# A change to a kernel

A Trainium2 kernel in raw Bass. Each change is traced through the code before it is run; then its result is given, and at the end why.

## The inputs

From the reference program:

~~~python
D_MODEL = 1024
BATCH = 1
SEQ = 256
DEPTH = 1
EPS = 1e-5
NEG_INF = -1e30
A_HEADS = 8
A_HEAD_DIM = 64
A_WIDTH = A_HEADS * A_HEAD_DIM
A_PATTERNS = ((128, 1), (512, 4), (2048, 16))
A_QBLOCK = 64
B_HEADS = 8
B_NOPE = 64
B_ROPE = 32
B_V = 64
B_WIDTH = B_HEADS * B_V
Q_LORA = 256
KV_LORA = 128
ROPE_THETA = 10000.0
B_QBLOCK = 128
OFF_QA = 0
OFF_KA = OFF_QA + A_WIDTH
OFF_VA = OFF_KA + A_WIDTH
OFF_CQ = OFF_VA + A_WIDTH
OFF_CKV = OFF_CQ + Q_LORA
OFF_KR = OFF_CKV + KV_LORA
OFF_GA = OFF_KR + B_ROPE
OFF_GB = OFF_GA + D_MODEL
IN_COLS = OFF_GB + D_MODEL
N_EXPERTS = 32
TOP_K = 4
D_EXPERT = D_MODEL
SWIGLU_LIMIT = 7.0
SWIGLU_ALPHA = 1.702
MOE_BLOCK = 256
kernel_name = "hybrid_dilated_mla_moe_encoder"
_drawn_inputs = setup_inputs
def setup_inputs(seed: int = 0) -> dict:
    key = jax.random.key(seed)
    ks = jax.random.split(key, 20)
    n = jax.random.normal
    f = jnp.float32
    return {
        "x": n(ks[0], (BATCH, SEQ, D_MODEL), f),
        "norm1_g": 1.0 + 0.02 * n(ks[1], (DEPTH, D_MODEL), f),
        "w_in": n(ks[2], (DEPTH, D_MODEL, IN_COLS), f) * D_MODEL ** -0.5,
        "q_a_norm_g": 1.0 + 0.02 * n(ks[3], (DEPTH, Q_LORA), f),
        "kv_a_norm_g": 1.0 + 0.02 * n(ks[4], (DEPTH, KV_LORA), f),
        "w_uq": n(ks[5], (DEPTH, Q_LORA, B_HEADS, B_NOPE + B_ROPE), f) * Q_LORA ** -0.5,
        "w_uk": n(ks[6], (DEPTH, KV_LORA, B_HEADS, B_NOPE), f) * KV_LORA ** -0.5,
        "w_uv": n(ks[7], (DEPTH, KV_LORA, B_HEADS, B_V), f) * KV_LORA ** -0.5,
        "w_a_out": n(ks[8], (DEPTH, A_WIDTH, D_MODEL), f) * A_WIDTH ** -0.5,
        "w_b_out": n(ks[9], (DEPTH, B_WIDTH, D_MODEL), f) * B_WIDTH ** -0.5,
        "w_o": n(ks[10], (DEPTH, D_MODEL, D_MODEL), f) * D_MODEL ** -0.5,
        "norm2_g": 1.0 + 0.02 * n(ks[11], (DEPTH, D_MODEL), f),
        "w_router": n(ks[12], (DEPTH, D_MODEL, N_EXPERTS), f) * D_MODEL ** -0.5,
        "b_router": 0.01 * n(ks[13], (DEPTH, N_EXPERTS), f),
        "w_gate_up": n(ks[14], (DEPTH, N_EXPERTS, D_MODEL, 2 * D_EXPERT), f) * D_MODEL ** -0.5,
        "b_gate_up": 0.02 * n(ks[15], (DEPTH, N_EXPERTS, 2 * D_EXPERT), f),
        "w_down": n(ks[16], (DEPTH, N_EXPERTS, D_EXPERT, D_MODEL), f) * D_EXPERT ** -0.5,
        "b_down": 0.02 * n(ks[17], (DEPTH, N_EXPERTS, D_MODEL), f),
        "final_g": 1.0 + 0.02 * n(ks[18], (D_MODEL,), f),
    }
def setup_inputs(seed=0):
    import zlib
    import numpy as np
    out = dict(_drawn_inputs(seed))
    spreads = {}
    factors = {'q_a_norm_g': 8.0,
     'kv_a_norm_g': 5.21,
     'b_gate_up': 5.153,
     'b_down': 24.136,
     'final_g': 24.584,
     'norm2_g': 3.252,
     'b_router': 4.075}
    for name, (base, spread) in spreads.items():
        noise = np.random.default_rng([zlib.crc32(name.encode()), seed]).standard_normal(out[name].shape)
        drawn = base * np.exp(spread * noise) if base else spread * noise
        out[name] = __import__('jax').numpy.asarray(drawn.astype(out[name].dtype))
    for name, factor in factors.items():
        out[name] = (out[name] * factor).astype(out[name].dtype)
    return out
~~~

## The kernel

This version passes the check below. Parts that the changes do not touch are left out, as marked.

~~~python
import math
from contextlib import ExitStack
import numpy as np
import concourse.bass as bass
from concourse import mybir
F32 = mybir.dt.float32
I32 = mybir.dt.int32
ALU = mybir.AluOpType
ACT = mybir.ActivationFunctionType
AX_X = mybir.AxisListType.X
P = 128
D = 1024
SEQ = 256
TT = SEQ // P
KT = D // P
# ... lines 16 to 18 left out
AW = HEADS * HD
NOPE, ROPE = 64, 32
# ... lines 21 to 23 left out
OFF_LATENT = 3 * AW
OFF_GATES = OFF_LATENT + LATENT
SCALE_A = HD ** -0.5
SCALE_B = QK_B ** -0.5
# ... lines 28 to 30 left out
E = 32
TOP = 4
F = D
LIMIT, ALPHA = 7.0, 1.702
CAP = 64
ROUNDS = SEQ // CAP
BANK = 512
SLOT = 2048
RING = 24
LATE = 16
FRONT = [("latent", 2), ("qk", 4), ("v", 2), ("uq", 1), ("uk", 1), ("uv", 1), ("gates", 8), ("out", 4), ("wo", 4)]
FIRST = {}
for _name, _n in FRONT:
    FIRST[_name] = sum(n for _, n in FRONT[:len(FIRST)])
N_FRONT = sum(n for _, n in FRONT)
UP_SLOTS = KT
DOWN_SLOTS = KT // 2
PER_EXPERT = UP_SLOTS + DOWN_SLOTS
PAIR = RING // PER_EXPERT
SPAN = 4
TURNS = E // PAIR
UNROLL = 2 * PAIR
def constants():
# ... lines 54 to 60 left out
    slot = np.arange(CAP)
    slots = np.tile(slot, (P, 1))
    before = (p[:, None] < p[None, :]).astype(np.float32)
    ones = np.ones((P, P))
# ... lines 65 to 69 left out
    parts = {"ident": ident, "slots": slots, "fold": fold, "cos": rope_cos, "sin": rope_sin, "before": before,
             "ones": ones, "dist": dist, "log_count": log_count}
    at, place = 0, {}
    for name, a in parts.items():
        place[name] = (at, a.shape[1])
        at += a.shape[1]
    return np.concatenate([a.astype(np.float32) for a in parts.values()], 1), place
def rows_of(w, per):
    k, n = w.shape[0] // P, w.shape[1]
    return w.reshape(k // per, per, P, n).transpose(0, 2, 1, 3).reshape(k // per, P, per * n)
def pack_front(w_in, w_uq, w_uk, w_uv, w_a_out, w_b_out, w_o):
    slots = list(rows_of(w_in[:, OFF_LATENT:OFF_GATES], 4)) + list(rows_of(w_in[:, 0:2 * AW], 2))
    slots += list(rows_of(w_in[:, 2 * AW:3 * AW], 4))
    slots += list(rows_of(w_uq.reshape(Q_RANK, -1), 2)) + [w_uk.reshape(KV_RANK, -1), w_uv.reshape(KV_RANK, -1)]
    for g in range(8):
        slots += list(rows_of(w_in[:, OFF_GATES + g * 2 * P:OFF_GATES + (g + 1) * 2 * P], KT))
# ... lines 86 to 92 stand in the diff
    return packed
def pack_experts(w_gate_up, w_down):
    ups = w_gate_up.reshape(E, KT // SPAN, SPAN, P, 2 * F).transpose(0, 1, 3, 2, 4).reshape(-1, P, SPAN * SLOT)
    downs = w_down.reshape(E, KT, P, D).transpose(0, 2, 1, 3).reshape(-1, P, SPAN * SLOT)
    return np.ascontiguousarray(ups), np.ascontiguousarray(downs)
def build(nc, x, norm1_g, q_a_norm_g, kv_a_norm_g, norm2_g, w_router, b_router, b_gate_up, b_down, final_g,
          front_slots, up_units, down_units, table, out):
    place = constants()[1]
    table_width = sum(n for _, n in place.values())
    fixed_width, front_width = place["cos"][0], place["dist"][0]
    with ExitStack() as ctx:
# ... lines 104 to 115 left out
        sums = sb("sums", [P, 16])
# ... lines 117 to 119 left out
        places = sb("places", [P, TT, ROUNDS * E])
# ... lines 121 to 135 left out
        scrap = held(0, TT, D)
        xrow = view("x", 0, TT, D)
# ... lines 138 to 149 left out
        gateT = view("g", 0, 2 * KT, SEQ)
        x2T = view("g", 2048, KT, SEQ)
# ... lines 152 to 166 left out
        pick = held(5120, TT, 2 * CAP)
# ... lines 168 to 173 left out
        router_w = held(3456, KT, E)
        router_b = held(3712, E)
        part_rows = held(3744, TT, P)
        logits, struck = (held(4096 + n * TT * (E + TOP), TT, E + TOP) for n in range(2))
        best, strike = (held(4240 + n * TT * 8, TT, 8) for n in range(2))
        chosen, expo = (held(4272 + n * TT * E, TT, E) for n in range(2))
# ... lines 180 to 187 left out
        slots, before, ones, fold = (cst(n) for n in ("slots", "before", "ones", "fold"))
        ps = ctx.enter_context(nc.psum_tensor("ps", [P, 8, BANK], F32))
        GATE, UP, Y, MIX = 4, 5, 6, 7
# ... lines 191 to 194 left out
        opened = sem("sums_opened")
        loaded = [sem(f"slot_loaded{s}") for s in range(RING)]
        grouped = [sem(f"group_loaded{g}") for g in range(RING // SPAN)]
        freed = sem("ring_freed")
        squares, power, ms = sem("squares"), sem("power"), sem("mean_squares")
# ... lines 200 to 208 left out
        s_done, max_ready, dve_step = sem("scores_done"), sem("max_ready"), sem("dve_step")
# ... lines 210 to 214 left out
        wo_done = sem("wo_done")
        x2_ready, x2_sq, h2_ready = sem("x2_ready"), sem("x2_squares"), sem("h2_ready")
        x2T_ps, x2T_v, x2T_a = sem("x2T_ps"), sem("x2T_vector"), sem("x2T_scalar")
        router_ready = sem("router_ready")
        part_done, part_ready, logit_done, top_ready, expo_ready = sem("part_done"), sem("part_ready"), sem("logit_done"), sem("top_ready"), sem("expo_ready")
        chosen_ready, rout_ready, count_done = sem("chosen_ready"), sem("rout_ready"), sem("count_done")
        first_gates, first_ps, down_bias_in = sem("first_gates"), sem("first_ps"), sem("down_bias_loaded")
        over_ready, moe_zero = sem("over_ready"), sem("moe_zero")
        pick_ready, gated_ready, gathered, gathered_low, xT_ready, xT_high = (sem(n) for n in ("pick_ready", "gated_ready", "gathered", "gathered_low", "xT_ready", "xT_high"))
        gT_done, gT_ready, up_done, clamped, sig_ready = (sem(n) for n in ("gatedT_done", "gatedT_ready", "up_done", "clamped", "sig_ready"))
        act_ready, actT_done, actT_ready, y_ready = (sem(n) for n in ("act_ready", "actT_done", "actT_ready", "y_ready"))
# ... lines 226 to 238 left out
        def slot(n, *shape):
            return shaped(ring[:, n % LATE, 0:int(np.prod(shape))], *shape)
        def front_loads(at):
            return len(range(at, N_FRONT, LATE)) if at < LATE else 0
        def through(name):
            return FIRST[name] + dict(FRONT)[name]
        def homes(pair, high):
            if pair % 2:
                return xT[:, 2:4] if high else xT[:, 0:2]
            return xT[:, 1:4:2] if high else xT[:, 0:3:2]
# ... lines 249 to 252 left out
        def _(sp):
# ... lines 254 to 259 left out
            for t in range(TT):
                sp.dma_start(xrow[:, t:t + 1, :], x_rows[:, t:t + 1, :]).then_inc(s_x[t], 16)
            with nc.allow_non_contiguous_dma(reason="norm weights as columns, 1k words"):
                sp.dma_start(g1[:, :], norm1_g[0].rearrange("(k p) -> p k", p=P)).then_inc(s_g1, 16)
            for n, (dst, src) in enumerate(front):
                if n >= LATE:
                    sp.wait_ge(freed, n - LATE + 1)
                sp.dma_start(dst, src).then_inc(loaded[n % LATE], 16)
# ... lines 268 to 272 left out
            def expert_load(i, at):
                g, part = divmod(at, SPAN)
                sp.dma_start(ring[:, at:at + 1, :], unit(i, g)[:, :, part * SLOT:(part + 1) * SLOT]).then_inc(loaded[at], 16)
            def after_front(ats):
                for at in ats:
                    sp.wait_ge(freed, max(range(at, N_FRONT, LATE)) + 1)
                    expert_load(0, at)
            after_front(range(11, 16))
            after_front(range(0, 2))
            sp.wait_ge(s_done, 2 * HEADS)
            for at in (16, 17):
                expert_load(0, at)
            after_front(range(2, 3))
            sp.wait_ge(pv_done, HEADS)
            for at in (18, 19):
                expert_load(0, at)
            after_front(range(3, 7))
            sp.wait_ge(ab_done, KT)
            expert_load(0, 20)
            after_front(range(7, 11))
# ... lines 293 to 307 stand in the diff
                    group_load(i, g)
            for at in range(RING):
                fine_load(TURNS - 1, at)
            sp.wait_ge(freed, N_FRONT + (TURNS - 1) * RING + PER_EXPERT + 1)
            sp.dma_start(gf, final_g.rearrange("(a d) -> a d", a=1).to_broadcast([P, D])).then_inc(s_gf, 16)
            sp.wait_ge(freed, N_FRONT + E * PER_EXPERT)
            sp.wait_ge(over_ready, 1)
            any_over = sp.value_load(over[0:1, ROUNDS * E:ROUNDS * E + 1])
            with sp.If(any_over > 0):
                done = sp.alloc_register("over_done_sp")
                sp.reg_mov(done, 0)
                with sp.Fori(1, ROUNDS) as r:
                    with sp.Fori(0, E) as e:
                        need = sp.value_load(over[0:1, bass.ds(r * E + e, 1)])
                        with sp.If(need > 0):
# ... lines 323 to 325 left out
                            sp.wait_ge(scattered, k + 1)
                            for j in range(UP_SLOTS // SPAN):
                                sp.dma_start(ring[:, SPAN * j:SPAN * (j + 1), :], up_rows[:, bass.ds(row + j, 1), :]).then_inc(v_loaded, 16)
                            for j in range(DOWN_SLOTS // SPAN):
                                at = UP_SLOTS + SPAN * j
                                sp.dma_start(ring[:, at:at + SPAN, :], down_rows[:, bass.ds(low + j, 1), :]).then_inc(v_loaded, 16)
# ... lines 332 to 335 left out
        def _(pool):
            pool.memset(eps[:, :], -0.5).then_inc(zeroed, 1)
            pool.wait_ge(zeroed, 1)
            for t in range(TT):
                pool.wait_ge(ms, t + 1)
                pool.tensor_tensor(sums[:, 2 + t:3 + t], sums[:, 2 + t:3 + t], eps[:, 0:1], ALU.pow).then_inc(power, 1)
# ... lines 342 to 344 left out
            pool.tensor_tensor(sums[:, 8:12], sums[:, 8:12], eps[:, 0:4], ALU.pow).then_inc(power, 1)
            steps = 0
            def turn(rows, a, b, heads):
                nonlocal steps
                half = ROPE // 2
# ... lines 350 to 353 left out
                pool.tensor_tensor(a, rows, c, ALU.mult).then_inc(pool_step, 1)
                pool.tensor_tensor(b, rows, s, ALU.mult).then_inc(pool_step, 1)
# ... lines 356 to 369 left out
            for k in range(HEADS):
                if k >= 2:
                    pool.wait_ge(max_ready, k - 1)
                pool.tensor_scalar(bias_a[:, k % 2, :], dist, -2.0 ** (-8.0 * (k + 1) / HEADS), None, ALU.mult).then_inc(pool_step, 1)
                steps += 1
                pool.wait_ge(pool_step, steps)
                pool.tensor_tensor(bias_a[:, k % 2, :], bias_a[:, k % 2, :], log_count, ALU.add).then_inc(biased, 1)
# ... lines 377 to 383 left out
            for n in range(2 * TT):
                t = n % TT
                pool.wait_ge(ms, 4 + n)
                pool.tensor_tensor(sums[:, 2 + t:3 + t], sums[:, 2 + t:3 + t], eps[:, 0:1], ALU.pow).then_inc(power, 1)
# ... lines 388 to 390 left out
        def _(act):
            act.dma_start(ident, table[:, 0:P]).then_inc(s_ident, 16)
            for t in range(TT):
                act.wait_ge(s_x[t], 16)
                act.activation(scrap[:, t, 0:BANK], xrow[:, t, 0:BANK], ACT.Square, scale=D ** -0.5,
                               accum_out=sums[:, 12 + 2 * t:13 + 2 * t]).then_inc(squares, 1)
            act.wait_ge(s_g1, 16)
            act.wait_ge(squares, TT)
            for j in (2, 3):
                act.wait_ge(hT_ps, j + 1)
                for k in range(2):
                    last = act.activation(hT[:, 2 * j + k, :], ps[:, j, k * SEQ:(k + 1) * SEQ], ACT.Copy,
                                          scale=g1[:, 2 * j + k:2 * j + k + 1])
# ... lines 404 to 411 left out
            act.dma_start(router_w, w_router[0].rearrange("(k p) e -> p k e", p=P)).then_inc(s_mid, 16)
            act.dma_start(router_b, b_router[0:1, :].to_broadcast([P, E])).then_inc(s_mid, 16)
            for t in range(TT):
                act.wait_ge(freed, through("latent"))
                act.activation(cn[:, t, 0:Q_RANK], ps[:, 4 + t, 0:Q_RANK], ACT.Square, accum_out=sums[:, 4 + t:5 + t])
                act.activation(cn[:, t, Q_RANK:], ps[:, 4 + t, Q_RANK:Q_RANK + KV_RANK], ACT.Square,
                               accum_out=sums[:, 6 + t:7 + t]).then_inc(lat_sq, 1)
            act.wait_ge(freed, through("qk"))
# ... lines 420 to 423 left out
            def exps(k):
                act.wait_ge(max_ready, k + 1)
                for t in range(TT):
                    src, scale = (probs[:, k % 2, t, :], 1.0) if k < HEADS else (ps[:, k % 2, t * SEQ:(t + 1) * SEQ], SCALE_B)
                    last = act.activation(probs[:, k % 2, t, :], src, ACT.Exp, bias=soft[:, k % 2, t:t + 1], scale=scale,
                                          accum_out=soft[:, k % 2, 2 + t:3 + t])
# ... lines 430 to 435 left out
            act.wait_ge(freed, through("v"))
# ... lines 437 to 439 left out
            for p in range(HEADS // 2):
# ... lines 441 to 445 left out
                if p < 2:
                    act.wait_ge(*((uq_half, 1), (freed, through("uq")))[p])
                    act.activation(qb[:, p, 0:5 * QK_B], ps[:, 6, 0:5 * QK_B], ACT.Copy)
                    act.activation(qb[:, p, 5 * QK_B:], ps[:, 7, 0:3 * QK_B], ACT.Copy).then_inc(qb_ready, 1)
                else:
                    act.wait_ge(freed, through(("uk", "uv")[p - 2]))
# ... lines 452 to 462 left out
            act.dma_start(xrow[:, :, :], x_rows).then_inc(s_xagain, 16)
            exps(HEADS)
            exps(HEADS + 1)
            for k in range(HEADS, 2 * HEADS):
                take_probsT(k)
                if k + 2 < 2 * HEADS:
                    exps(k + 2)
            for q in range(4):
                act.dma_start(up_bias[q * E:(q + 1) * E, :], b_gate_up[0][:, q * BANK:(q + 1) * BANK]).then_inc(s_bias, 16)
            act.dma_start(g2, norm2_g[0:1, :].to_broadcast([P, D])).then_inc(s_bias, 16)
            act.wait_ge(cleared, 2)
            for n in range(2):
                act.dma_start(y_e[n * CAP:n * CAP + E, :], b_down[0][:, n * BANK:(n + 1) * BANK]).then_inc(down_bias_in, 16)
# ... lines 476 to 488 stand in the diff
                act.wait_ge(top_ready, t + 1)
                last = act.activation(expo[:, t, :], logits[:, t, 0:E], ACT.Exp, bias=sums[:, 12 + t:13 + t])
            last.then_inc(expo_ready, 1)
            act.activation(warm[:, 1:2], eps[:, 0:1], ACT.Sigmoid)
            def take_gatedT(b, bank=MIX):
                return act.activation(gatedT[:, b].rearrange("p a b -> p (a b)"), ps[:, bank, 0:TT * P], ACT.Copy)
            def take_xT(pair, high, bank=UP):
# ... lines 496 to 504 stand in the diff
                    act.wait_ge(gT_done, e + 1)
                    take_gatedT(u % 2).then_inc(gT_ready, 1)
                    act.wait_ge(clamped, e + 1)
                    act.activation(sig, gate_c, ACT.Sigmoid, scale=ALPHA).then_inc(sig_ready, 1)
                    if not (isinstance(i, int) and e >= E - PAIR):
                        act.wait_ge(gathered, e + 2)
                        take_xT(u // PAIR + 1, u % PAIR).then_inc(xT_ready, 1)
                    act.wait_ge(freed, i * (UNROLL * PER_EXPERT) + (N_FRONT + (u + 1) * PER_EXPERT))
                    act.activation(y_e, ps[:, Y, :], ACT.Copy).then_inc(y_ready, 1)
            with act.Fori(0, E // UNROLL - 1) as i:
                experts(i)
            experts(E // UNROLL - 1)
            act.wait_ge(over_ready, 1)
            any_over = act.value_load(over[0:1, ROUNDS * E:ROUNDS * E + 1])
            with act.If(any_over > 0):
                done = act.alloc_register("over_done_act")
                act.reg_mov(done, 0)
                with act.Fori(1, ROUNDS) as r:
                    with act.Fori(0, E) as e:
                        need = act.value_load(over[0:1, bass.ds(r * E + e, 1)])
                        with act.If(need > 0):
                            k = act.snap(done)
                            act.wait_ge(v_gathered, k + 1)
                            act.activation(xT_over, ps[:, MIX, :].rearrange("p (k s) -> p k s", k=KT), ACT.Copy).then_inc(v_xT, 1)
                            act.wait_ge(v_gTd, k + 1)
                            take_gatedT(0).then_inc(v_gT, 1)
                            act.wait_ge(v_cl, k + 1)
                            act.activation(sig, gate_c, ACT.Sigmoid, scale=ALPHA).then_inc(v_sig, 1)
                            act.wait_ge(v_yd, k + 1)
                            act.activation(y_e, ps[:, Y, :], ACT.Copy).then_inc(v_y, 1)
# ... lines 535 to 538 left out
            for t in range(TT):
                for n in range(2):
                    act.wait_ge(*((first_banks, 1), (first_banks, 2), (first_banks, 3), (scattered, 1))[2 * t + n])
                    act.activation(h2[:, t, n * BANK:(n + 1) * BANK], ps[:, 2 * t + n, :], ACT.Square, scale=D ** -0.5,
                                   accum_out=sums[:, 4 + 2 * t + n:5 + 2 * t + n]).then_inc(fin_sq, 1)
            for m in range(2 * TT):
                t, a = m // 2, m % 2 * BANK
                act.wait_ge(fin_ready, m + 1)
                act.dma_start(out_rows[:, t:t + 1, a:a + BANK], final[:, t:t + 1, a:a + BANK]).then_inc(s_out, 16)
            act.wait_ge(s_out, 16 * 2 * TT)
        @block.vector
        def _(dve):
            step = [0]
            def step_wait():
                dve.wait_ge(dve_step, step[0])
            def stepped(ins):
                ins.then_inc(dve_step, 1)
                step[0] += 1
            for t in range(TT):
# ... lines 558 to 560 left out
                step_wait()
                dve.wait_ge(squares, t + 1)
                dve.scalar_tensor_tensor(out=sums[:, 2 + t:3 + t], in0=sums[:, 12 + 2 * t:13 + 2 * t], scalar=EPS,
                                         in1=sums[:, 13 + 2 * t:14 + 2 * t], op0=ALU.add, op1=ALU.add).then_inc(ms, 1)
                dve.wait_ge(power, t + 1)
                dve.tensor_scalar(xs[:, t, :], xrow[:, t, :], sums[:, 2 + t:3 + t], None, ALU.mult).then_inc(xs_ready, 1)
            dve.wait_ge(s_g1, 16)
            for j in (0, 1):
                dve.wait_ge(hT_ps, j + 1)
                dve.tensor_tensor(hT[:, 2 * j:2 * j + 2, :], ps[:, j, :].rearrange("p (a b) -> p a b", a=2),
                                  g1[:, 2 * j:2 * j + 2].unsqueeze(2).to_broadcast([P, 2, SEQ]), ALU.mult).then_inc(hT_v, 1)
            dve.wait_ge(lat_sq, TT)
            stepped(dve.tensor_scalar(sums[:, 8:10], sums[:, 4:6], 1.0 / Q_RANK, EPS, ALU.mult, ALU.add))
            dve.tensor_scalar(sums[:, 10:12], sums[:, 6:8], 1.0 / KV_RANK, EPS, ALU.mult, ALU.add).then_inc(ms, 1)
# ... lines 575 to 577 left out
            dve.wait_ge(power, 3)
# ... lines 579 to 582 left out
            dve.wait_ge(freed, through("qk"))
# ... lines 584 to 593 left out
            dve.tensor_scalar(cT[:, 2, :], ps[:, 5, 0:SEQ], gkv[:, 0:1], None, ALU.mult).then_inc(cT_ready, 1)
            def maxes(k):
                dve.wait_ge(s_done, k + 1)
                b = k % 2
                if k < HEADS:
                    dve.wait_ge(biased, k + 1)
                    for t in range(TT):
                        at = P * (TT - 1 - t)
# ... lines 602 to 605 left out
                step_wait()
                dve.tensor_scalar(soft[:, b, 0:2], soft[:, b, 6:8], -1.0 if k < HEADS else -SCALE_B, None, ALU.mult).then_inc(max_ready, 1)
            def norms(k):
# ... lines 609 to 611 left out
                step_wait()
# ... lines 613 to 618 left out
            def take_gates(g):
                dve.wait_ge(freed, FIRST["gates"] + g + 1)
                dve.tensor_copy(gateT[:, 2 * g:2 * g + 2, :], ps[:, 6 + g % 2, :].rearrange("p (a b) -> p a b", a=2)).then_inc(gz_ready, 1)
# ... lines 622 to 639 left out
            dve.tensor_tensor(router_w, router_w, g2_col[:, :].unsqueeze(2).to_broadcast([P, KT, E]), ALU.mult).then_inc(router_ready, 1)
# ... lines 641 to 648 left out
            take_o(7)
            for d in range(KT):
                dve.wait_ge(ab_done, d + 1)
                dve.wait_ge(gates_on, d % 4 + 1)
                stepped(dve.tensor_tensor(gateT[:, d:d + KT + 1:KT, :], gateT[:, d:d + KT + 1:KT, :],
                                          ps[:, d % 4, :].rearrange("p (a b) -> p a b", a=2), ALU.mult))
                step_wait()
                dve.tensor_tensor(gateT[:, d, :], gateT[:, d, :], gateT[:, KT + d, :], ALU.add).then_inc(merged, 1)
            dve.wait_ge(s_const, 32)
            dve.wait_ge(s_xagain, 16)
            dve.wait_ge(s_bias, 16 * 5)
# ... lines 660 to 677 stand in the diff
                                                 in1=router_b[:, :], op0=ALU.mult, op1=ALU.add))
                step_wait()
                stepped(dve.max(best[:, t, :], logits[:, t, 0:E]))
                step_wait()
                stepped(dve.tensor_copy(strike[:, t, 0:TOP], best[:, t, 0:TOP]))
                dve.tensor_scalar(sums[:, 12 + t:13 + t], best[:, t, 0:1], -1.0, None, ALU.mult).then_inc(top_ready, 1)
                step_wait()
                stepped(dve.match_replace(struck[:, t, :], strike[:, t, :], logits[:, t, :], -BIG))
                step_wait()
                dve.tensor_scalar(chosen[:, t, :], struck[:, t, 0:E], -BIG, None, ALU.is_equal).then_inc(chosen_ready, 1)
            def normed(t, n):
# ... lines 689 to 716 stand in the diff
                return last
            def build_gated(b, e, je):
                for t in range(TT):
                    dve.tensor_scalar(gated[:, b, t, :].rearrange("p (n s) -> p n s", n=2), slots.unsqueeze(1).to_broadcast([P, 2, CAP]), places[:, t, bass.ds(je, 1)], routing[:, t, bass.ds(e, 1)],
                                      ALU.is_equal, ALU.mult)
                return dve.tensor_copy(expert_row[:, b, :], fold[:, bass.ds(e, 1)].to_broadcast([P, CAP]))
            def clamp_gate():
# ... lines 724 to 734 stand in the diff
                stepped(dve.tensor_scalar(over[0:1, r * E:(r + 1) * E], counts[0:1, TT * E:(TT + 1) * E], float(CAP * r), None, ALU.is_gt))
            stepped(dve.tensor_reduce(sums[0:1, 14:15], counts[0:1, TT * E:(TT + 1) * E], AX_X, ALU.max))
# ... lines 737 to 743 stand in the diff
            stepped(dve.tensor_reduce(sums[:, 4:6], expo[:, :, :], AX_X, ALU.add))
            step_wait()
            stepped(dve.reciprocal(sums[:, 6:8], sums[:, 4:6]))
            step_wait()
            for t in range(TT):
                last = dve.tensor_scalar(routing[:, t, 0:E], expo[:, t, :], sums[:, 6 + t:7 + t], None, ALU.mult)
            last.then_inc(rout_ready, 1)
            dve.wait_ge(rout_ready, 1)
            dve.wait_ge(moe_zero, 4)
            for n in range(2):
                a = n * CAP
# ... lines 755 to 757 left out
            dve.wait_ge(first_ps, 1)
            build_gated(1, 1, 1).then_inc(gated_ready, 1)
            with dve.Fori(0, E // UNROLL) as i:
                for u in range(UNROLL):
                    e = i * UNROLL + u
                    if u % PAIR == 0:
                        dve.wait_ge(gathered, e + 1)
                        build_picks(0, e + PAIR)
                        build_picks(1, e + PAIR + 1).then_inc(pick_ready, 1)
                    dve.wait_ge(up_done, e + 1)
                    clamp_up().then_inc(clamped2, 1)
                    dve.wait_ge(freed, i * (UNROLL * PER_EXPERT) + (N_FRONT + u * PER_EXPERT + UP_SLOTS))
# ... lines 770 to 772 left out
                    dve.scalar_tensor_tensor(out=up_c, in0=up_c, scalar=1.0, in1=gate_c, op0=ALU.add, op1=ALU.mult).then_inc(raised, 1)
                    dve.wait_ge(raised, e + 1)
                    dve.wait_ge(sig_ready, e + 1)
                    dve.tensor_tensor(act_v, up_c, sig, ALU.mult).then_inc(act_ready, 1)
                    dve.wait_ge(actT_done, e + 1)
                    dve.tensor_copy(actT, ps[:, MIX, :]).then_inc(actT_ready, 1)
# ... lines 779 to 781 left out
            with dve.If(any_over > 0):
# ... lines 783 to 785 left out
                with dve.Fori(1, ROUNDS) as r:
                    with dve.Fori(0, E) as e:
                        need = dve.value_load(over[0:1, bass.ds(r * E + e, 1)])
                        with dve.If(need > 0):
# ... lines 790 to 798 left out
                            dve.scalar_tensor_tensor(out=up_c, in0=up_c, scalar=1.0, in1=gate_c, op0=ALU.add, op1=ALU.mult).then_inc(v_raised, 1)
                            dve.wait_ge(v_raised, k + 1)
                            dve.wait_ge(v_sig, k + 1)
                            dve.tensor_tensor(act_v, up_c, sig, ALU.mult).then_inc(v_act, 1)
                            dve.wait_ge(v_aTd, k + 1)
                            dve.tensor_copy(actT, ps[:, MIX, :]).then_inc(v_aT, 1)
# ... lines 805 to 808 left out
            def last_norm(t, n):
                dve.wait_ge(power, 6 + t)
                dve.scalar_tensor_tensor(out=final[:, t, n * BANK:(n + 1) * BANK], in0=ps[:, 2 * t + n, :], scalar=sums[:, 2 + t:3 + t],
                                         in1=gf[:, n * BANK:(n + 1) * BANK], op0=ALU.mult, op1=ALU.mult).then_inc(fin_ready, 1)
# ... lines 813 to 822 left out
        def _(pe):
            def arrived(n):
                pe.wait_ge(loaded[n % LATE], 16 * (n // LATE + 1))
# ... lines 826 to 885 left out
            for k in range(KT):
# ... lines 887 to 896 left out
                if k % 4 == 3:
                    last.then_inc(freed, 1)
            def latent_part(n):
# ... lines 900 to 902 left out
                if n < 2:
# ... lines 904 to 907 left out
                    last.then_inc((uq_half, freed)[n], 1)
# ... lines 909 to 911 left out
                last.then_inc(freed, 1)
# ... lines 913 to 935 left out
            def gates(g):
# ... lines 937 to 944 left out
                last.then_inc(freed, 1)
# ... lines 946 to 971 left out
            mix_out(3, 0).then_inc(freed, 1)
            pe.wait_ge(o_ready, HEADS)
            arrived(FIRST["out"] + 1)
            for d in range(4):
                mix_out(d, 1).then_inc(ab_done, 1)
            arrived(FIRST["out"] + 2)
            arrived(FIRST["out"] + 3)
            for d in range(4, KT):
                pe.wait_ge(merged, d - 3)
                last = mix_out(d, 0)
                if d in (4, 7):
# ... lines 983 to 989 stand in the diff
                last.then_inc(x2T_ps, 1)
            def route(t, j):
# ... lines 992 to 998 stand in the diff
                pe.wait_ge(part_ready, t + 1)
                pe.matmul(ps[:, 5, t * E:(t + 1) * E], part_rows[:, t, :], fold[:, 0:E], start=True, stop=True).then_inc(logit_done, 1)
# ... lines 1001 to 1063 stand in the diff
                return last
            def gather_over():
                for k in range(KT):
                    for t in range(TT):
                        last = pe.matmul(ps[:, MIX, k * CAP:(k + 1) * CAP], h2[:, t, k * P:(k + 1) * P], pick[:, t, 0:CAP], start=t == 0, stop=t == TT - 1)
                return last
            def turn(rows, bank=MIX):
                for c in range(4):
                    last = pe.transpose(ps[:, bank, c * P:(c + 1) * P], rows[:, c * P:(c + 1) * P], ident)
                return last
            def turn_gated(b, bank=MIX):
                for t in range(TT):
                    last = pe.transpose(ps[:, bank, t * P:(t + 1) * P], gated[:, b, t, :], ident)
                return last
# ... lines 1078 to 1090 left out
            def up_biases(b):
                for bank, n in ((GATE, 0), (UP, 1), (GATE, 1), (UP, 0)):
                    rows = slice(E * (2 * (bank - GATE) + n), E * (2 * (bank - GATE) + n + 1))
                    pe.matmul(ps[n * CAP:(n + 1) * CAP, bank, :], expert_row[rows, b, :], up_bias[rows, :], start=False, stop=False,
                              skip_group_check=True)
            def down_tile(k, w):
                for n in range(2):
                    last = pe.matmul(ps[n * CAP:(n + 1) * CAP, Y, :], lhs(actT, k), w[:, n * BANK:(n + 1) * BANK],
                                     start=k == 0, stop=k == KT - 1, skip_group_check=True)
                return last
            def scatter(b, n):
                t, half = divmod(n, 2)
# ... lines 1103 to 1110 stand in the diff
            def experts(i):
                static = isinstance(i, int)
                for u in range(UNROLL):
                    e = i * UNROLL + u
                    b = u % 2
                    pair = u // PAIR
                    def use(j):
                        at = u % PAIR * PER_EXPERT + j
                        turn = i * (UNROLL // PAIR) + pair
                        if static and fine(turn, at):
                            pe.wait_ge(loaded[at], 16 * (front_loads(at) + sum(fine(n, at) for n in range(turn + 1))))
                        elif at % SPAN == 0:
                            pe.wait_ge(grouped[at // SPAN], i * (16 * UNROLL // PAIR) + 16 * (pair - 1))
                        return halves(at)
                    for k in range(KT):
# ... lines 1126 to 1134 stand in the diff
                                pe.wait_ge(y_ready, 1)
                            turn_gated(b).then_inc(gT_done, 1)
                        if k == 6:
                            up_biases(b)
                    following = not (static and e >= E - PAIR)
                    pe.wait_ge(y_ready, e + 1)
                    for n in range(2 * TT):
# ... lines 1142 to 1148 stand in the diff
                    pe.wait_ge(act_ready, e + 1)
                    turn(act_v).then_inc(actT_done, 1)
                    if following:
                        for k in range(4 * b + 1, 4 * b + 4):
                            last = gather(k)
                        last.then_inc(gathered, 1)
                    pe.wait_ge(actT_ready, e + 1)
                    for j in range(DOWN_SLOTS):
                        w = use(UP_SLOTS + j)
                        down_tile(2 * j, w[0])
                        down_tile(2 * j + 1, w[1]).then_inc(freed, 1)
                    if following:
                        pe.wait_ge(xT_ready, e + 2)
# ... lines 1162 to 1165 left out
            pe.wait_ge(y_ready, E + 1)
# ... lines 1167 to 1170 left out
            with pe.If(any_over > 0):
                done = pe.alloc_register("over_done_pe")
                pe.reg_mov(done, 0)
                with pe.Fori(1, ROUNDS) as r:
                    with pe.Fori(0, E) as e:
                        need = pe.value_load(over[0:1, bass.ds(r * E + e, 1)])
                        with pe.If(need > 0):
# ... lines 1178 to 1181 left out
                            turn_gated(0).then_inc(v_gTd, 1)
# ... lines 1183 to 1220 left out
~~~

## The check

Each version is built for the chip and then run in the instruction-level simulator with its race detector on. The run must end, and the outputs must be finite and agree with the reference within bounds. A version can fail by a data race, a semaphore race, a deadlock, NaN or inf, wrong values, a read of memory that it has not written, or a refusal by the build. The simulator fills memory that was never written with NaN and refuses most reads of bytes that still belong to an earlier tile.

## Change 1, to the kernel above

~~~diff
--- before.py
+++ after.py
@@ -86,7 +86,8 @@
     for half in range(2):
         for w in (w_a_out, w_b_out):
             slots += list(rows_of(w[:, half * BANK:(half + 1) * BANK], 4))
-    slots += list(rows_of(w_o, 2))
+    for half in range(2):
+        slots += list(rows_of(w_o[:, half * BANK:(half + 1) * BANK], 4))
     packed = np.zeros((len(slots), P, SLOT), np.float32)
     for n, a in enumerate(slots):
         packed[n, :, :a.shape[1]] = a
@@ -293,15 +294,17 @@
             expert_load(0, 21)
             sp.wait_ge(part_done, TT)
             expert_load(0, 22)
-            sp.wait_ge(opened, 1)
-            expert_load(0, 23)
             def group_load(i, g):
                 sp.wait_ge(freed, i * RING + (N_FRONT - RING + SPAN * (g + 1)))
                 sp.dma_start(ring[:, SPAN * g:SPAN * (g + 1), :], unit(i, g)).then_inc(grouped[g], 16)
             def fine_load(i, at):
                 sp.wait_ge(freed, i * RING + (N_FRONT - RING + at + 1))
                 expert_load(i, at)
-            for at in range(RING):
+            for at in range(4):
+                fine_load(1, at)
+            sp.wait_ge(opened, 1)
+            expert_load(0, 23)
+            for at in range(4, RING):
                 fine_load(1, at)
             with sp.Fori(2, TURNS - 1) as i:
                 for g in range(RING // SPAN):
@@ -476,13 +479,19 @@
             for n in range(4):
                 act.wait_ge(gz_ready, 8)
                 act.activation(gateT[:, n:2 * KT:4, :], gateT[:, n:2 * KT:4, :], ACT.Sigmoid).then_inc(gates_on, 1)
-            for t in range(TT):
-                for n in range(2):
-                    act.wait_ge(x2_ready, 2 * t + n + 1)
-                    act.activation(scrap[:, t, n * BANK:(n + 1) * BANK], xrow[:, t, n * BANK:(n + 1) * BANK], ACT.Square, scale=D ** -0.5,
-                                   accum_out=sums[:, 4 + 2 * t + n:5 + 2 * t + n]).then_inc(x2_sq, 1)
-                act.wait_ge(x2T_ps, 2 * t + 2)
+            def x2_square(t, n):
+                act.wait_ge(x2_ready, 2 * n + t + 1)
+                act.activation(scrap[:, t, n * BANK:(n + 1) * BANK], xrow[:, t, n * BANK:(n + 1) * BANK], ACT.Square, scale=D ** -0.5,
+                               accum_out=sums[:, 4 + 2 * t + n:5 + 2 * t + n]).then_inc(x2_sq, 1)
+            def take_x2T(t):
+                act.wait_ge(x2T_ps, 3 + t)
                 act.activation(x2T[:, 4:8, t * P:(t + 1) * P], ps[:, 2 * t + 1, :].rearrange("p (a b) -> p a b", a=4), ACT.Copy).then_inc(x2T_a, 1)
+            x2_square(0, 0)
+            x2_square(1, 0)
+            x2_square(0, 1)
+            take_x2T(0)
+            x2_square(1, 1)
+            take_x2T(1)
             act.wait_ge(zeroed, 1)
             act.activation(warm[:, 0:1], eps[:, 0:1], ACT.Exp)
             for t in range(TT):
@@ -496,9 +505,9 @@
                 return act.activation(homes(pair, high).rearrange("p u k s -> p k u s"),
                                       ps[:, bank, :].rearrange("p (k u s) -> p k u s", k=4, u=2), ACT.Copy)
             act.wait_ge(gathered_low, 1)
-            take_xT(0, 0, MIX).then_inc(xT_ready, 1)
+            take_xT(0, 0, Y).then_inc(xT_ready, 1)
             act.wait_ge(first_ps, 1)
-            take_gatedT(1).then_inc(y_ready, 1)
+            take_gatedT(1, Y).then_inc(y_ready, 1)
             def experts(i):
                 for u in range(UNROLL):
                     e = i * UNROLL + u
@@ -660,18 +669,18 @@
             dve.wait_ge(moe_zero, 3)
             counts = ps[:, GATE, P:P + (TT + 1) * E]
             def residual(t, n):
-                dve.wait_ge(*((wo_done, 1), (wo_done, 1), (wo_done, 2), (freed, through("wo")))[2 * t + n])
+                dve.wait_ge(*((wo_done, 1), (freed, FIRST["wo"] + 2), (wo_done, 2), (freed, through("wo")))[2 * n + t])
                 dve.tensor_tensor(xrow[:, t, n * BANK:(n + 1) * BANK], xrow[:, t, n * BANK:(n + 1) * BANK], ps[:, 4 + 2 * t + n, :],
                                   ALU.add).then_inc(x2_ready, 1)
             def take_x2T(t):
-                dve.wait_ge(x2T_ps, 2 * t + 1)
+                dve.wait_ge(x2T_ps, t + 1)
                 dve.tensor_copy(x2T[:, 0:4, t * P:(t + 1) * P], ps[:, 2 * t, :].rearrange("p (a b) -> p a b", a=4)).then_inc(x2T_v, 1)
             def mean_square(t):
                 return dve.scalar_tensor_tensor(out=sums[:, 2 + t:3 + t], in0=sums[:, 4 + 2 * t:5 + 2 * t], scalar=EPS,
                                                 in1=sums[:, 5 + 2 * t:6 + 2 * t], op0=ALU.add, op1=ALU.add)
             def choose(t):
                 dve.wait_ge(part_done, t + 1)
-                dve.tensor_copy(part_rows[:, t, :], ps[:, 4, 0:P]).then_inc(part_ready, 1)
+                dve.tensor_copy(part_rows[:, t, :], ps[:, (4, 0)[t], 0:P]).then_inc(part_ready, 1)
                 dve.wait_ge(power, 4 + t)
                 dve.wait_ge(logit_done, t + 1)
                 stepped(dve.scalar_tensor_tensor(out=logits[:, t, 0:E], in0=ps[:, 5, t * E:(t + 1) * E], scalar=sums[:, 2 + t:3 + t],
@@ -689,28 +698,38 @@
                 a = n * BANK
                 dve.scalar_tensor_tensor(out=h2[:, t, a:a + BANK], in0=xrow[:, t, a:a + BANK], scalar=sums[:, 2 + t:3 + t], in1=g2[:, a:a + BANK],
                                          op0=ALU.mult, op1=ALU.mult).then_inc(h2_ready, 1)
+            def build_places(r):
+                return dve.tensor_scalar(places[:, :, r * E:(r + 1) * E], struck[:, :, 0:E], -float(1 + CAP * r), None, ALU.add)
+            def first_picks(t):
+                dve.wait_ge(chosen_ready, t + 1)
+                dve.wait_ge(count_done, t + 1)
+                stepped(dve.scalar_tensor_tensor(out=struck[:, t, 0:E], in0=counts[:, t * E:(t + 1) * E], scalar=1.0, in1=chosen[:, t, :],
+                                                 op0=ALU.add, op1=ALU.mult))
+                step_wait()
+                stepped(dve.tensor_scalar(places[:, t, 0:E], struck[:, t, 0:E], -1.0, None, ALU.add))
+                step_wait()
+                for b in range(PAIR):
+                    last = dve.tensor_scalar(pick[:, t, b * CAP:(b + 1) * CAP], slots, places[:, t, b:b + 1], None, ALU.is_equal)
+                last.then_inc(pick_ready, 1)
             residual(0, 0)
+            take_x2T(0)
+            residual(1, 0)
+            take_x2T(1)
             residual(0, 1)
-            take_x2T(0)
-            dve.wait_ge(x2_sq, 2)
+            dve.wait_ge(x2_sq, 3)
             mean_square(0).then_inc(ms, 1)
+            dve.wait_ge(power, 4)
+            normed(0, 0)
+            normed(0, 1)
             choose(0)
-            residual(1, 0)
-            normed(0, 0)
-            take_x2T(1)
-            normed(0, 1)
             residual(1, 1)
+            first_picks(0)
             dve.wait_ge(x2_sq, 4)
             mean_square(1).then_inc(ms, 1)
             choose(1)
             normed(1, 0)
-            dve.wait_ge(chosen_ready, TT)
-            dve.wait_ge(count_done, 1)
-            stepped(dve.scalar_tensor_tensor(out=struck[:, :, 0:E], in0=counts[:, 0:TT * E].rearrange("p (t e) -> p t e", t=TT),
-                                             scalar=1.0, in1=chosen[:, :, :], op0=ALU.add, op1=ALU.mult))
-            step_wait()
-            def build_places(r):
-                return dve.tensor_scalar(places[:, :, r * E:(r + 1) * E], struck[:, :, 0:E], -float(1 + CAP * r), None, ALU.add)
+            first_picks(1)
+            normed(1, 1)
             def build_picks(b, je):
                 for t in range(TT):
                     last = dve.tensor_scalar(pick[:, t, b * CAP:(b + 1) * CAP], slots, places[:, t, bass.ds(je, 1)], None, ALU.is_equal)
@@ -724,11 +743,6 @@
                 return dve.tensor_scalar(gate_c, ps[:, GATE, :], LIMIT, None, ALU.min)
             def clamp_up():
                 return dve.tensor_scalar(up_c, ps[:, UP, :], LIMIT, -LIMIT, ALU.min, ALU.max)
-            stepped(build_places(0))
-            step_wait()
-            build_picks(0, 0)
-            build_picks(1, 1).then_inc(pick_ready, 1)
-            normed(1, 1)
             for r in range(1, ROUNDS):
                 stepped(build_places(r))
             for r in range(ROUNDS):
@@ -737,7 +751,7 @@
             step_wait()
             dve.tensor_scalar(over[0:1, ROUNDS * E:ROUNDS * E + 1], sums[0:1, 14:15], float(CAP), None, ALU.is_gt).then_inc(over_ready, 1)
             dve.wait_ge(gathered, 1)
-            dve.tensor_copy(homes(0, 1).rearrange("p u k s -> p k u s"), ps[:, Y, :].rearrange("p (k u s) -> p k u s", k=4, u=2)).then_inc(xT_high, 1)
+            dve.tensor_copy(homes(0, 1).rearrange("p u k s -> p k u s"), ps[:, MIX, :].rearrange("p (k u s) -> p k u s", k=4, u=2)).then_inc(xT_high, 1)
             dve.wait_ge(expo_ready, 1)
             stepped(dve.tensor_tensor(expo[:, :, :], expo[:, :, :], chosen[:, :, :], ALU.mult))
             step_wait()
@@ -983,7 +997,7 @@
                     last.then_inc(freed, 1)
                 mix_out(d, 1).then_inc(ab_done, 1)
             def turn_rows(t, j):
-                pe.wait_ge(x2_ready, 2 * t + j + 1)
+                pe.wait_ge(x2_ready, 2 * j + t + 1)
                 for k in range(4):
                     a = (4 * j + k) * P
                     last = pe.transpose(ps[:, 2 * t + j, k * P:(k + 1) * P], xrow[:, t, a:a + P], ident)
@@ -992,7 +1006,7 @@
                 pe.wait_ge((x2T_v, x2T_a)[j], t + 1)
                 for q in range(4):
                     k = 4 * j + q
-                    last = pe.matmul(ps[q * E:(q + 1) * E, 4, 0:P], router_w[:, k, :], x2T[:, k, t * P:(t + 1) * P], start=j == 0, stop=j == 1)
+                    last = pe.matmul(ps[q * E:(q + 1) * E, (4, 0)[t], 0:P], router_w[:, k, :], x2T[:, k, t * P:(t + 1) * P], start=j == 0, stop=j == 1)
                 if j == 1:
                     last.then_inc(part_done, 1)
             def add_parts(t):
@@ -1001,63 +1015,62 @@
             def open_sums(t, n):
                 return pe.matmul(ps[:, 2 * t + n, :], ident, xrow[:, t, n * BANK:(n + 1) * BANK], start=True, stop=False, skip_group_check=True)
             def project(t, k, n):
-                w = slot(FIRST["wo"] + k // 2, 2, D)
-                return pe.matmul(ps[:, 4 + 2 * t + n, :], gateT[:, k, t * P:(t + 1) * P], w[:, k % 2, n * BANK:(n + 1) * BANK],
+                w = slot(FIRST["wo"] + 2 * n + k // 4, 4, BANK)
+                return pe.matmul(ps[:, 4 + 2 * t + n, :], gateT[:, k, t * P:(t + 1) * P], w[:, k % 4, :],
                                  start=k == 0, stop=k == KT - 1)
+            counts = ps[:, GATE, P:P + (TT + 1) * E]
             for k in range(KT):
-                if k % 2 == 0:
-                    arrived(FIRST["wo"] + k // 2)
+                if k % 4 == 0:
+                    arrived(FIRST["wo"] + k // 4)
                 pe.wait_ge(merged, k + 1)
-                for n in range(2):
-                    last = project(0, k, n)
+                last = project(0, k, 0)
                 if k == 0:
                     last.then_inc(freed, 1)
             last.then_inc(wo_done, 1)
+            for k in range(KT):
+                last = project(1, k, 0)
+                if k % 4 == 3:
+                    last.then_inc(freed, 1)
+                if k == 3:
+                    turn_rows(0, 0)
             pe.wait_ge(router_ready, 1)
             pe.wait_ge(s_const, 32)
             for k in range(KT):
-                last = project(1, k, 0)
+                if k % 4 == 0:
+                    arrived(FIRST["wo"] + 2 + k // 4)
+                last = project(0, k, 1)
                 if k == 3:
-                    turn_rows(0, 0)
-                    turn_rows(0, 1)
+                    turn_rows(1, 0)
                 if k == 5:
                     route(0, 0)
-                    route(0, 1)
             last.then_inc(wo_done, 1)
-            add_parts(0)
             for k in range(KT):
                 last = project(1, k, 1)
-                if k % 2:
+                if k % 4 == 3:
                     last.then_inc(freed, 1)
-                if k == 3:
-                    turn_rows(1, 0)
-            open_sums(0, 0)
-            turn_rows(1, 1)
-            route(1, 0)
-            route(1, 1)
-            counts = ps[:, GATE, P:P + (TT + 1) * E]
+                if k == 2:
+                    turn_rows(0, 1)
+                if k == 4:
+                    route(0, 1)
+                if k == 5:
+                    route(1, 0)
+                if k == 6:
+                    add_parts(0)
             pe.wait_ge(chosen_ready, 1)
-            add_parts(1)
             pe.matmul(counts[:, 0:E], before, chosen[:, 0, :], start=True, stop=True, skip_group_check=True)
             pe.matmul(counts[:, 2 * E:3 * E], ones, chosen[:, 0, :], start=True, stop=False, skip_group_check=True)
-            pe.matmul(counts[:, E:2 * E], ones, chosen[:, 0, :], start=False, stop=False, skip_group_check=True)
-            open_sums(0, 1)
-            pe.wait_ge(chosen_ready, 2)
-            pe.matmul(counts[:, E:2 * E], before, chosen[:, 1, :], start=False, stop=True, skip_group_check=True)
-            pe.matmul(counts[:, 2 * E:3 * E], ones, chosen[:, 1, :], start=False, stop=True, skip_group_check=True).then_inc(count_done, 1)
-            open_sums(1, 0)
+            pe.matmul(counts[:, E:2 * E], ones, chosen[:, 0, :], start=False, stop=False, skip_group_check=True).then_inc(count_done, 1)
+            turn_rows(1, 1)
+            route(1, 1)
             def picked(bank, q, k, t, first, last):
                 return pe.matmul(ps[:, bank, q * 2 * CAP:(q + 1) * 2 * CAP], h2[:, t, k * P:(k + 1) * P], pick[:, t, :], start=first, stop=last,
                                  skip_group_check=True)
-            def gather_first():
-                for t in range(TT):
-                    for k in range(KT):
-                        if k % 4 == 0:
-                            pe.wait_ge(h2_ready, 2 * t + k // 4 + 1)
-                        last = picked((MIX, Y)[k // 4], k % 4, k, t, t == 0 and k % 4 == 0, t == TT - 1)
-                        if t == TT - 1 and k == 3:
-                            last.then_inc(gathered_low, 1)
-                last.then_inc(gathered, 1)
+            def gather_first(t, ks):
+                for k in ks:
+                    if k % 4 == 0:
+                        pe.wait_ge(h2_ready, 2 * t + k // 4 + 1)
+                    last = picked((Y, MIX)[k // 4], k % 4, k, t, t == 0 and k % 4 == 0, t == TT - 1)
+                return last
             def gather(k):
                 for t in range(TT):
                     last = picked(UP, k % 4, k, t, t == 0, t == TT - 1)
@@ -1103,8 +1116,16 @@
                 rows = slice(half * CAP, (half + 1) * CAP)
                 return pe.matmul(ps[:, n, :], gatedT[rows, b, t, :], y_e[rows, :], start=False, stop=False, skip_group_check=True)
             pe.wait_ge(pick_ready, 1)
-            gather_first()
-            open_sums(1, 1).then_inc(opened, 1)
+            gather_first(0, range(0, 2))
+            add_parts(1)
+            gather_first(0, range(2, 8))
+            pe.wait_ge(chosen_ready, 2)
+            pe.matmul(counts[:, E:2 * E], before, chosen[:, 1, :], start=False, stop=True, skip_group_check=True)
+            pe.matmul(counts[:, 2 * E:3 * E], ones, chosen[:, 1, :], start=False, stop=True, skip_group_check=True).then_inc(count_done, 1)
+            open_sums(0, 0)
+            pe.wait_ge(pick_ready, 2)
+            gather_first(1, range(0, 4)).then_inc(gathered_low, 1)
+            gather_first(1, range(4, 8)).then_inc(gathered, 1)
             pe.wait_ge(over_ready, 1)
             pe.wait_ge(down_bias_in, 32)
             pe.wait_ge(xT_ready, 1)
@@ -1126,9 +1147,13 @@
                         if static and e == 0 and k == 4:
                             pe.wait_ge(xT_high, 1)
                         up_tile(homes(pair, k // 4)[:, b, k % 4, :], k, use(k), up_done).then_inc(freed, 1)
-                        if static and e == 0 and k == 1:
+                        if static and e == 0 and k in (0, 1, 2):
+                            last = open_sums(*((0, 1), (1, 0), (1, 1))[k])
+                            if k == 2:
+                                last.then_inc(opened, 1)
+                        if static and e == 0 and k == 3:
                             pe.wait_ge(first_gates, 1)
-                            turn_gated(1).then_inc(first_ps, 1)
+                            turn_gated(1, Y).then_inc(first_ps, 1)
                         if k == 5:
                             pe.wait_ge(gated_ready, e + 1)
                             if static and e == 0:
@@ -1142,7 +1167,7 @@
                         scatter(1 - b, n)
                     if following:
                         if b == 0:
-                            pe.wait_ge(pick_ready, i * (UNROLL // PAIR) + (pair + 2))
+                            pe.wait_ge(pick_ready, i * (UNROLL // PAIR) + (pair + 3))
                         pe.wait_ge(clamped2, e + 1)
                         gather(4 * b)
                     pe.wait_ge(gT_ready, e + 1)
~~~

### Trace

1. Hunks in order.
- `pack_front`: `w_o` is packed as two column halves, four row tiles per slot.
- SP: `fine_load(1, 0..3)` goes ahead of `wait_ge(opened, 1)` and slot 23.
- ACT: squares and x2T takes are reordered, with new `x2_ready` and `x2T_ps` indices.
- ACT: the first `take_xT` and `take_gatedT` read bank Y (6).
- DVE: `residual`, `take_x2T` and `choose` get new indices; the t=1 parts sit in bank 0.
- DVE: `first_picks(t)` increments `pick_ready` per t, and `normed` moves.
- DVE: the `xT_high` copy reads MIX (7).
- PE: `turn_rows`, `route` and `project` are reindexed; the wo loops, counts, `gather_first` and `open_sums` are rescheduled.
- PE: `open_sums` enters expert 0, where `turn_gated(1)` moves from k == 1 to k == 3 and to bank Y; the pick wait becomes `pair + 3`.

2. Packing and `freed`. FRONT sums to 27, and `FIRST["wo"]` is 23. Each half gives `rows_of(…, 4)`, 2 slots of 4*512 = 2048 columns, so 4 slots in all. `project` reads slot `23 + 2n + k//4`, row `k % 4`, which matches. The old code raised `freed` once at k == 0 and four times in `project(1, k, 1)`. The new code raises it at k == 0 (23), at k = 3 and 7 of `project(1, k, 0)` (24, 25), and at k = 3 and 7 of `project(1, k, 1)` (26, 27). Slot 23's last reader is `project(1, 3, 0)`, exactly where 24 is reached. `arrived` runs for 23, 24, 25 and 26 before first use. The totals agree.

3. Residual waits, index 2n+t. (0,0): `wo_done` 1, bank 4. (1,0): `freed` 25, bank 6 complete. (0,1): `wo_done` 2, bank 5. (1,1): `freed` 27, bank 7. The DVE increments `x2_ready` in the order (0,0), (1,0), (0,1), (1,1), so 2j+t+1 is right in `turn_rows` and in `x2_square`. The transposes run (0,0), (1,0), (0,1), (1,1); the DVE waits for 1 and 2, ACT for 3 and 4. These match.

4. Can the wo phase deadlock? `turn_rows(0,0)` at k=3 needs only `wo_done` 1. `turn_rows(1,0)` needs `freed` 25, already reached, and the DVE's `take_x2T(0)`. `route(0,0)` needs `x2T_v` 1. `turn_rows(0,1)` needs `wo_done` 2, already raised. `route(0,1)` needs `x2T_a` 1, which ACT gives after three squares and `x2T_ps` 3. `add_parts(0)` needs `part_ready` 1; before it the DVE waits for `x2_sq` 3, `power` 4 and `part_done` 1, all reachable. No cycle here.

5. Bank 0 is reused for `route(1, ·)`. Its earlier reader is `take_x2T(0)`, bounded by `x2T_v` 1; `route(1,0)` waits for 2. Between `route(1,0)` (start) and `route(1,1)` (no start), PE touches banks 5, 7, 4 and 3, so the bits in bank 0 survive. `open_sums(0,0)` overwrites bank 0 after `chosen_ready` 2, later than the DVE's part copy. Bank 4's `route(0, ·)` pair is likewise separated only by writes to banks 5 and 7.

6. Counts in bank 4. The second start=True matmul clears all the bank's bits, so the start=False write to columns E:2E overwrites, as it must; the Trainium skill's PSUM page states this rule. Columns 0:E hold finished data. `count_done` 1 lets the DVE read t=0. The next PE write to bank 4 follows `pick_ready` 1 and `chosen_ready` 2, so that read is over. The t=1 matmuls add to E:2E and 2E:3E without another start. `count_done` 2 precedes the t=1 read and the `over` reads; `over_ready` then gates the up tiles.

7. Does the bank 5 logit write collide? `add_parts(0)` follows `x2_ready` 3, waited for in `turn_rows(0,1)`. `add_parts(1)` follows `chosen_ready` 1, after the first logit read. Closed.

8. `first_picks`. The `struck` result is stepped, waited for, written to `places`, stepped and waited for again, then used as a pointer scalar. That covers the DVE's stale-scalar hazard. For t=1 the waits are `chosen_ready` 2 and `count_done` 2. The later `build_places(r)` reads both halves of `struck` after the same step waits. PE uses pick[0] after `pick_ready` 1 and pick[1] after 2, on disjoint bytes.

9. Is `normed(0, ·)` early? The wait for `power` 4 is added explicitly. `x2_sq` 3 implies `x2_ready` 3, so both t=0 halves of xrow are written. `x2_square(1,1)` waits for `residual(1,1)`, later on the DVE than both t=0 norms, so a layout sharing bytes with `scrap` gains no unordered pair there. The `h2` declaration is left out.

10. DVE and PE after `pick_ready` 1. PE runs k=0..1, then `add_parts(1)`, needing `part_ready` 2 from `choose(1)`. That needs `x2_sq` 4 and `part_done` 2, both available: ACT performs (1,1) and then `take_x2T(1)`, and PE issued `route(1,1)` earlier. `first_picks(1)` needs `count_done` 2, issued after t=0 gathering, which needs only `h2_ready` 2. The last `gather_first` needs `h2_ready` 4, from `normed(1,1)`. It ends.

11. Banks Y and MIX. Low k accumulate in 6, high k in 7, each with one start at t=0, k%4==0. Residual reads of 6 and 7 precede `pick_ready` 1. ACT reads 6 after `gathered_low` while PE writes only 7. The DVE reads 7 after `gathered`. `turn_gated(1, Y)` at k=3 follows PE's `xT_ready` 1. MIX is next written at k=5, after `xT_high` at k=4 and `y_ready` 1, which also covers ACT's read of Y. The DVE builds `gated[1]` for expert 1 after `first_ps`; PE needs `gated_ready` 1 only at k=5.

12. `open_sums` on banks 1, 2 and 3 at k = 0, 1, 2: prior readers are bounded by `x2T_a` 1, `x2T_v` 2 and `x2T_a` 2. Scatters into them come after the k loop. Is xrow overwritten early? Slot 23 still loads only after `opened`, now at k=2, by when `h2_ready` 4 has passed. Slot 22 waits for `part_done` 2.

13. SP order. `fine_load(1, 3)` waits for `freed` 24+3+4 = 31, up tile k=3 of expert 0, which needs neither slot 23 nor anything later. Slot 23 belongs to expert 1. Per-slot load order remains turn 0, then turn 1, so the `loaded` thresholds hold.

14. `pick_ready` now starts at 2. At e=0 the DVE raises it to 3 after `gathered` 1, and PE waits for 0+0+3. At e=2, pair=1, PE waits for 4, the second refill. At i=1, e=4 it waits for 5. The last following even expert, e=28 (i=7, pair 0), waits for 17, the fifteenth refill. These are consistent.

15. The riskiest new access is route t=1 in bank 0 followed by `open_sums(0, 0)`; `wait_ge(chosen_ready, 2)` closes it. No printed line yields a fault, and the arithmetic is unchanged, so the forecast is a pass. What risk remains lies in the unprinted layouts.

Verdict before the run: it passes the check (chance of passing: 88 in 100).

### Result

The version passed the check. It also gave the right result on a Trainium2 chip.

## Why change 1 passed

A near version failed with a data race:

~~~text
PsumBankConflict: PSUM bank conflict (core 0): DVE READ(ps) and the earlier PE WRITE(ps) both use PSUM bank 4, partitions 0-31, and nothing orders them: the earlier instruction is PE instruction #542 and engine DVE is only synchronized with PE instructions through #540.
Prior Instruction I-2130 :  PE Matmult out=[dt.float32@ps_set+2208:[[4096, 128], [1, 32]]] in=[dt.float32@work_set+4272:[[7040, 128], [1, 32]], dt.float32@work_set+3328:[[7040, 128], [1, 128]]] start_tensor_calc=False stop_tensor_calc=False tile_size=(128, 128) tile_position=(0, 0) 
[cut]
~~~

From that version to this one:

~~~diff
--- before.py
+++ after.py
@@ -1058,7 +1058,7 @@
                     add_parts(0)
             pe.wait_ge(chosen_ready, 1)
-            pe.matmul(counts[:, 0:E], before, chosen[:, 0, :], start=True, stop=True, skip_group_check=True).then_inc(count_done, 1)
+            pe.matmul(counts[:, 0:E], before, chosen[:, 0, :], start=True, stop=True, skip_group_check=True)
             pe.matmul(counts[:, 2 * E:3 * E], ones, chosen[:, 0, :], start=True, stop=False, skip_group_check=True)
-            pe.matmul(counts[:, E:2 * E], ones, chosen[:, 0, :], start=False, stop=False, skip_group_check=True)
+            pe.matmul(counts[:, E:2 * E], ones, chosen[:, 0, :], start=False, stop=False, skip_group_check=True).then_inc(count_done, 1)
             turn_rows(1, 1)
             route(1, 1)
~~~

The tight place is PSUM bank 4. `first_picks(0)` now reads `counts[:, 0:E]` after `count_done` 1, and the t=0 matmuls write three column ranges of that bank. The passing version puts `.then_inc(count_done, 1)` on the last of the three, the `ones` product into `counts[:, E:2 * E]`. Matmuls complete in program order, so the increment covers all three. PE's next write to bank 4 waits for `pick_ready` 1 and `chosen_ready` 2, both raised after the DVE's read.

The near version raised `count_done` on the first matmul, into `counts[:, 0:E]`. Its message names a PE write at `ps_set+2208` with start and stop both False: 4*512 + 128 + 32 = 2208, which is `counts[:, E:2 * E]`. DVE was synchronized through #540 and the conflicting write is #542, so two further bank-4 matmuls followed the increment. The DVE's columns were final, yet the bank was shared.

The deciding rule is in the message and in the Trainium skill's PSUM page: two engines must be ordered per bank and quadrant, disjoint columns included. The kernel before the change had one increment, on the last counts matmul of both halves, and that protected all its reads of `counts`.

The trace in hindsight. The forecast was right. Step 6 decided it: it has `count_done` 1 release the t=0 read and bounds PE's next bank-4 write by `pick_ready` 1 and `chosen_ready` 2. It never quotes that the increment sits on the last of three matmuls, which is the point the near version breaks, and step 15 ranks bank 0 as riskiest instead. Step 5 is false in "separated only by writes to banks 5 and 7": `turn_rows(0, 1)` runs at k == 2 of the last projection and writes bank 1, between `route(0, 0)` and `route(0, 1)`. The bits in bank 4 still survive. The pass and the chip run settle the doubt in step 15 about the unprinted layouts, for this input.

To carry over. When one wait on a PSUM result is split into partial waits, check that each increment sits on the last matmul into that bank before the reader runs, or on a later one, not on the one that finishes the reader's own columns, and that the next write to the bank waits for the read.
